# A change to a kernel

A Trainium2 kernel in Tile. Each change is traced through the code before it is run; then its result is given, and at the end why.

## The inputs

From the reference program:

~~~python
D_MODEL = 1024
BATCH = 1
SEQ = 2048
DEPTH = 1
N_MIXERS = 2
EPS = 1e-6
GLA_HEADS = 4
GLA_DK = D_MODEL // 2 // GLA_HEADS
GLA_DV = D_MODEL // GLA_HEADS
GLA_GATE_RANK = 16
GLA_GATE_TAU = 16.0
GLA_CHUNK = 64
GLA_IN = 2 * GLA_HEADS * GLA_DK + GLA_HEADS * GLA_DV + GLA_GATE_RANK + GLA_HEADS * GLA_DV
MLA_HEADS = 8
MLA_NOPE = 128
MLA_ROPE = 64
MLA_V = D_MODEL // MLA_HEADS
MLA_Q_LORA = D_MODEL // 4
MLA_KV_LORA = D_MODEL // 8
MLA_IN = MLA_Q_LORA + MLA_KV_LORA + MLA_ROPE
MLA_SCALE = (MLA_NOPE + MLA_ROPE) ** -0.5
ROPE_THETA = 10000.0
Q_BLOCK = 128
MOE_GROUPS = 8
MOE_PER_GROUP = 8
MOE_EXPERTS = MOE_GROUPS * MOE_PER_GROUP
MOE_TOPK = 2
MOE_FF = D_MODEL // 4
MOE_BLOCK = 128
kernel_name = 'hybrid_gla_mla_hier_moe'
_drawn_inputs = setup_inputs
def setup_inputs(seed: int = 0) -> dict:
    key = jax.random.key(seed)
    ks = jax.random.split(key, 24)
    f32 = jnp.float32
    n_gla = (DEPTH + N_MIXERS - 1) // N_MIXERS
    n_mla = DEPTH // N_MIXERS
    def nrm(k, shape, fan_in):
        return jax.random.normal(k, shape, f32) * (fan_in ** -0.5)
    def gain(k, shape):
        return 1.0 + 0.1 * jax.random.normal(k, shape, f32)
    x = jax.random.normal(ks[0], (BATCH, SEQ, D_MODEL), f32)
    offsets = jax.random.randint(ks[1], (BATCH, 1), 0, 4096, dtype=jnp.int32)
    positions = offsets + jnp.arange(SEQ, dtype=jnp.int32)[None, :]
    return {
        'x': x,
        'positions': positions,
        'attn_norm': gain(ks[2], (DEPTH, D_MODEL)),
        'ffn_norm': gain(ks[3], (DEPTH, D_MODEL)),
        'final_norm': gain(ks[4], (D_MODEL,)),
        'gla_w_in': nrm(ks[5], (n_gla, D_MODEL, GLA_IN), D_MODEL),
        'gla_w_gate': nrm(ks[6], (n_gla, GLA_GATE_RANK, GLA_HEADS * GLA_DK), GLA_GATE_RANK),
        'gla_b_gate': 0.1 * jax.random.normal(ks[7], (n_gla, GLA_HEADS * GLA_DK), f32),
        'gla_out_norm': gain(ks[8], (n_gla, GLA_DV)),
        'gla_w_o': nrm(ks[9], (n_gla, GLA_HEADS * GLA_DV, D_MODEL), GLA_HEADS * GLA_DV),
        'mla_w_in': nrm(ks[10], (n_mla, D_MODEL, MLA_IN), D_MODEL),
        'mla_q_norm': gain(ks[11], (n_mla, MLA_Q_LORA)),
        'mla_w_uq': nrm(ks[12], (n_mla, MLA_Q_LORA, MLA_HEADS, MLA_NOPE + MLA_ROPE), MLA_Q_LORA),
        'mla_kv_norm': gain(ks[13], (n_mla, MLA_KV_LORA)),
        'mla_w_uk': nrm(ks[14], (n_mla, MLA_KV_LORA, MLA_HEADS, MLA_NOPE), MLA_KV_LORA),
        'mla_w_uv': nrm(ks[15], (n_mla, MLA_KV_LORA, MLA_HEADS, MLA_V), MLA_KV_LORA),
        'mla_w_o': nrm(ks[16], (n_mla, MLA_HEADS * MLA_V, D_MODEL), MLA_HEADS * MLA_V),
        'moe_w_group': nrm(ks[17], (DEPTH, D_MODEL, MOE_GROUPS), D_MODEL),
        'moe_w_expert': nrm(ks[18], (DEPTH, D_MODEL, MOE_EXPERTS), D_MODEL),
        'moe_w1': nrm(ks[19], (DEPTH, MOE_EXPERTS, D_MODEL, MOE_FF), D_MODEL),
        'moe_w3': nrm(ks[20], (DEPTH, MOE_EXPERTS, D_MODEL, MOE_FF), D_MODEL),
        'moe_w2': nrm(ks[21], (DEPTH, MOE_EXPERTS, MOE_FF, D_MODEL), MOE_FF),
    }
def setup_inputs(seed=0):
    import zlib
    import numpy as np
    out = dict(_drawn_inputs(seed))
    spreads = {}
    factors = {}
    for name, (base, spread) in spreads.items():
        noise = np.random.default_rng([zlib.crc32(name.encode()), seed]).standard_normal(out[name].shape)
        drawn = base * np.exp(spread * noise) if base else spread * noise
        out[name] = __import__('jax').numpy.asarray(drawn.astype(out[name].dtype))
    for name, factor in factors.items():
        out[name] = (out[name] * factor).astype(out[name].dtype)
    return out
~~~

## The kernel

This version passes the check below. Parts that the changes do not touch are left out, as marked.

~~~python
from collections import deque
from contextlib import ExitStack
import numpy as np
import concourse.bass as bass
import concourse.tile as tile
from concourse import mybir
from concourse._compat import with_exitstack
from concourse.masks import make_identity
F32 = mybir.dt.float32
F32R = mybir.dt.float32r
BF16 = mybir.dt.bfloat16
I32 = mybir.dt.int32
U32 = mybir.dt.uint32
AF = mybir.ActivationFunctionType
OP = mybir.AluOpType
PSUM = bass.MemoryType.PSUM
DRAM = bass.MemoryType.DRAM
S = 2048
D = 1024
NT = S // 128
NK = D // 128
H = 4
DK = 128
DV = 256
RANK = 16
TAU = 16.0
EPS = 1e-6
CH = 64
MID = 32
BLK = 512
NB = S // BLK
E = 64
FF = 256
GR = 8
BIG = 1.0e30
NBIG = 30
NA = 96 + RANK
WARM = 14
W2 = 2 * D
WIDE = (9, 10)
PAIRS = 8
XBS = 3
YS = 3
MERGE = 3
CAP = 96
ROWS = CAP // 16
MORE = 128
SLOTS = CAP + MORE * ((S + 12 - CAP + MORE - 1) // MORE)
NSENT = 4 * S
ORDER = [i % GR * (E // GR) + i // GR for i in range(E)]
NTAIL = 29
LN_EXP = "natural_log_exp_and_others"
def split(nc, hi, lo, src, scale=None, eng=None):
    eng = eng or nc.vector
    if scale is None:
        nc.scalar.activation(hi, src, AF.Copy)
        eng.tensor_tensor(lo, src, hi.bitcast(F32), op=OP.subtract)
    else:
        nc.scalar.activation(hi, src, AF.Copy, scale=scale)
        eng.scalar_tensor_tensor(lo, src, scale, hi.bitcast(F32), op0=OP.mult, op1=OP.subtract)
def mm3(nc, out, x, w, start, stop):
    nc.tensor.matmul(out, x[0], w[0], start=start, stop=False)
    nc.tensor.matmul(out, x[0], w[1], start=False, stop=False)
    nc.tensor.matmul(out, x[1], w[0], start=False, stop=stop)
def rsqrt_mean(nc, pool, ssq, n, width, tag):
    v = pool.tile([128, width], F32, name=tag + "v")
    nc.vector.tensor_scalar(v, ssq, 1.0 / n, EPS, op0=OP.mult, op1=OP.add)
    y = pool.tile([128, width], F32, name=tag + "y")
    nc.scalar.activation(y, v, AF.Ln)
    nc.scalar.activation(y, y, AF.Exp, scale=-0.5)
    t = pool.tile([128, width], F32, name=tag + "t")
    nc.vector.tensor_tensor(t, y, y, op=OP.mult)
    nc.vector.tensor_tensor(t, t, v, op=OP.mult)
    nc.vector.tensor_scalar(t, t, -0.5, 1.5, op0=OP.mult, op1=OP.add)
    nc.vector.tensor_tensor(y, y, t, op=OP.mult)
    return y
def big_tile(big, dtype=F32R):
    return big.tile([128, D], dtype, name="big")
class Slots:
    def __init__(self):
        self.pools, self.owner = [], {}
    def add(self, pool, n):
        self.pools.append([pool, n])
    def tile(self, dtype=F32R):
        for p in self.pools:
            if p[1]:
                p[1] -= 1
                t = big_tile(p[0], dtype)
                self.owner[id(t)] = (p, t)
                return t
        raise AssertionError("no slot is free")
    def free(self, *tiles):
        for t in tiles:
            self.owner.pop(id(t))[0][1] += 1
    def room(self):
        return sum(p[1] for p in self.pools)
def phase_gla(tc, c, a, s, big, ep):
    nc = tc.nc
    with ExitStack() as ctx:
        one = ctx.enter_context(tc.tile_pool(name="g_one", bufs=1, side="right", reuse_waits="tile"))
        wk = ctx.enter_context(tc.tile_pool(name="g_wk", bufs=1, side="right", reuse_waits="tile"))
        vp = ctx.enter_context(tc.tile_pool(name="g_vp", bufs=6, side="right", reuse_waits="tile"))
        sm = ctx.enter_context(tc.tile_pool(name="g_sm", bufs=2, side="right", reuse_waits="tile"))
        ps = ctx.enter_context(tc.tile_pool(name="g_ps", bufs=1, space=PSUM, reuse_waits="tile"))
        ident = c["ident"]
        warm = ps.tile([128, BLK], F32, name="misc", bufs=2)
        for _ in range(11):
            nc.tensor.matmul(warm[:, 0:128], c["ones"], c["ones"], start=True, stop=True)
        g_attn = one.tile([128, NK], F32, name="g_attn")
        nc.scalar.dma_start(g_attn, a["attn_norm"].rearrange("(k p) -> p k", p=128), allow_slow_non_contiguous=True)
        WQ, WV, HT, halves = {}, {}, {}, {}
        def raw_wqk(h, j):
            r = big_tile(big, F32)
            nc.sync.dma_start(r, a["w_qk"][h, :, j * D:(j + 1) * D])
            return r
        def raw_wvr(h, j):
            r = big_tile(big, F32)
            nc.sync.dma_start(r, a["w_vr"][h, :, j * D:(j + 1) * D])
            return r
        def split_w(raw, first, width, store, h, parts=None, eng=None):
            if (h, first, width) not in halves:
                halves[h, first, width] = big_tile(big), big_tile(big)
            hi, lo = halves[h, first, width]
            for i in parts or range(D // width):
                sl = slice(i * width, (i + 1) * width)
                split(nc, hi[:, sl], lo[:, sl], raw[:, sl], g_attn[:, first + i:first + i + 1], eng)
                store[h, first + i] = (hi[:, sl], lo[:, sl])
        def raw_x(b, j):
            r = big_tile(big, F32)
            nc.sync.dma_start(r, a["xT"][b, :, j * D:(j + 1) * D])
            return r
        def split_x(b, j, raw, eng=None):
            hi, lo = big_tile(big), big_tile(big)
            split(nc, hi, lo, raw, eng=eng)
            HT[0, b, j] = (hi, lo)
        def store_x(b, j):
            hi, lo = HT[0, b, j]
            nc.sync.dma_start(s["hT"][b, j, 0], hi.bitcast(F32))
            nc.sync.dma_start(s["hT"][b, j, 1], lo.bitcast(F32))
        def load_x(h, b, j):
            hi, lo = big_tile(big), big_tile(big)
            nc.sync.dma_start(hi.bitcast(F32), s["hT"][b, j, 0])
            nc.sync.dma_start(lo.bitcast(F32), s["hT"][b, j, 1])
            HT[h, b, j] = (hi, lo)
        rx = {}
        def pieces(src, n):
            r = big_tile(big, F32)
            w = D // n
            return r, [lambda i=i: nc.sync.dma_start(r[:, i * w:(i + 1) * w], src[:, i * w:(i + 1) * w]) for i in range(n)]
        def split_half(b, j, raw, i):
            if i == 0:
                HT[0, b, j] = big_tile(big), big_tile(big)
            hi, lo = HT[0, b, j]
            sl = slice(i * BLK, (i + 1) * BLK)
            split(nc, hi[:, sl], lo[:, sl], raw[:, sl])
# ... lines 156 to 167 left out
        onorm = one.tile([128, 2], F32, name="onorm")
# ... lines 169 to 177 left out
        wg = one.tile([128, H * DK], F32R, name="wg")
        aT = one.tile([128, S], F32R, name="aT")
        nc.gpsimd.memset(aT.bitcast(F32), 1.0)
        wa = one.tile([128, NK, NA], F32R, name="wa")
        nc.gpsimd.memset(wa.bitcast(F32), 0.0)
        reset = one.tile([128, BLK], F32, name="reset")
        nc.gpsimd.memset(reset, 1.0)
        nc.gpsimd.memset(reset.rearrange("p (c i) -> p c i", i=CH)[:, :, 0:1], 0.0)
        upto = one.tile([128, 128], I32, name="upto")
        diff = one.tile([128, 128], F32, name="diff")
        nc.gpsimd.iota(diff, pattern=[[1, 128]], base=0, channel_multiplier=-1, allow_small_or_imprecise_dtypes=True)
        ATs = []
        for i in range(2):
            t = one.tile([128, 128], F32, name=f"AT{i}")
# ... lines 192 to 207 left out
        table = [LN_EXP]
        def ln_exp():
            if table[0] != LN_EXP:
                nc.scalar.preload_act_table_set(LN_EXP)
                table[0] = LN_EXP
        rs2 = one.tile([128, NT], F32, name="rs2")
        rsh = one.tile([128, NT], F32, name="rsh")
        DG = {}
        XS = {}
        def load_stats(b, t):
            XS[b, t] = sm.tile([128, D], F32, name="xs") if b else big_tile(big, F32)
            nc.sync.dma_start(XS[b, t], a["x"][b * BLK + t * 128:b * BLK + (t + 1) * 128, :])
        def square(b, t):
            if t == 0:
                XS[b] = sm.tile([128, 4], F32, name="xssq")
            if b == 0 and t > 1:
                nc.vector.scalar_tensor_tensor(XS[b, t], XS[b, t], 1.0, XS[b, t], op0=OP.mult, op1=OP.mult,
                                               accum_out=XS[b][:, t:t + 1])
            else:
                nc.scalar.activation(XS[b, t], XS[b, t], AF.Square, accum_out=XS[b][:, t:t + 1])
        def stats(b):
            ssq = XS[b]
            ln_exp()
            r = rsqrt_mean(nc, sm, ssq, D, 4, "xr")
            sl = slice(4 * b, 4 * b + 4)
            nc.vector.tensor_tensor(rs2[:, sl], r, r, op=OP.mult)
            nc.vector.tensor_scalar(rsh[:, sl], r, 0.5, None, op0=OP.mult)
            DG[b] = one.tile([128, 4, 128], F32, name="dg")
            for t in range(4):
                nc.vector.tensor_scalar(DG[b][:, t, :], ident, r[:, t:t + 1], None, op0=OP.mult)
        PA = {}
        def proj_a(b):
            proj_a_mm(b)
            proj_a_out(b)
        def proj_a_mm(b):
            dg = DG[b]
            p = ps.tile([128, BLK], F32, name="misc", bufs=2)
            for k in range(NK):
                hi, lo = xk(0, b, k)
                nc.tensor.matmul(p[0:NA, :], wa[:, k, :], hi, start=(k == 0), stop=False)
                nc.tensor.matmul(p[0:NA, :], wa[:, k, :], lo, start=False, stop=(k == NK - 1))
            bc = ps.tile([128, BLK], F32, name="misc", bufs=2)
            for t in range(4):
                nc.tensor.matmul(bc[:, t * 128:(t + 1) * 128], c["ones"], dg[:, t, :], start=True, stop=True)
            PA[b] = p, bc
        def proj_a_out(b):
            p, bc = PA[b]
            blk = slice(b * BLK, (b + 1) * BLK)
            r = DG[b].rearrange("p t i -> p (t i)")
            nc.scalar.activation(r, bc, AF.Copy)
            nc.vector.tensor_tensor(p[0:NA, :], p[0:NA, :], r[0:NA], op=OP.mult)
            nc.scalar.activation(aT[0:NA, blk], p[0:NA, :], AF.Copy)
            lo = slice(64, 64 + RANK)
            nc.vector.tensor_tensor(aT[lo, blk], p[lo, :], aT[lo, blk].bitcast(F32), op=OP.subtract)
        def xk(h, b, k):
            hi, lo = HT[h, b, k // 2]
            sl = slice(k % 2 * BLK, (k % 2 + 1) * BLK)
            return hi[:, sl], lo[:, sl]
        Q, K, V, GT, G = {}, {}, {}, {}, {}
        def proj_qk(n, which, k0=0, k1=NK):
            h, b = divmod(n, NB)
            if k0 == 0:
                for w in which:
                    (Q, K)[w][n] = ps.tile([128, BLK], F32, name="pq" if w == 0 else "pk")
            for k in range(k0, k1):
                for w in which:
                    o = slice(w * DK, (w + 1) * DK)
                    hi, lo = WQ[h, k]
                    mm3(nc, (Q, K)[w][n], (hi[:, o], lo[:, o]), xk(h, b, k), k == 0, k == NK - 1)
        PV = {}
        def proj_vr(n, t, k0=0, k1=NK, tag="pvr"):
            h, b = divmod(n, NB)
            if k0 == 0:
                PV[n, t] = ps.tile([128, 512], F32, name=tag, bufs=2)
            sl = slice(t * 128, (t + 1) * 128)
            for k in range(k0, k1):
                hi, lo = xk(h, b, k)
                mm3(nc, PV[n, t], (hi[:, sl], lo[:, sl]), WV[h, k], k == 0, k == NK - 1)
        def proj_vr_out(n, t):
            h, b = divmod(n, NB)
            p = PV[n, t]
            col = slice(4 * b + t, 4 * b + t + 1)
            v = vp.tile([128, 2, DV], F32R, name="v")
            split(nc, v[:, 0, :], v[:, 1, :], p[:, :DV], rs2[:, col])
            V[n, t] = v
            g = vp.tile([128, DV], F32, name="gt")
            nc.scalar.activation(g, p[:, DV:], AF.Tanh, scale=rsh[:, col])
            table[0] = None
            nc.vector.scalar_tensor_tensor(g, g, 1.0, p[:, DV:], op0=OP.add, op1=OP.mult)
            GT[n, t] = g
        NC = BLK // CH
        NP = BLK // 128
        def gates(n):
            h, b = divmod(n, NB)
            z = ps.tile([128, BLK], F32, name="misc", bufs=2)
            nc.tensor.matmul(z, wg[:, h * DK:(h + 1) * DK], aT[:, b * BLK:(b + 1) * BLK], start=True, stop=True)
            t = wk.tile([128, BLK], F32, name="gt_t")
# ... lines 305 to 309 left out
            g = wk.tile([128, BLK], F32, name="gt_g")
            nc.vector.tensor_tensor_scan(g, reset, t, 0.0, OP.mult, OP.add)
            G[n] = (t, g)
        def decays(n):
# ... lines 314 to 316 left out
            qA = wk.tile([128, BLK], F32, name="qA")
            kA = wk.tile([128, BLK], F32, name="kA")
            eI = wk.tile([128, BLK], F32, name="eI")
            eS = wk.tile([128, BLK], F32, name="eS")
            dec = sm.tile([128, NC], F32, name="dec")
            dec2 = sm.tile([128, NP], F32, name="dec2")
# ... lines 323 to 332 left out
        def products(n):
            qA, kA, eI, eS, decp, dec2 = G[n]
            qX = wk.tile([128, NP, 3, CH], F32, name="qX")
            kX = wk.tile([128, NP, 3, CH], F32, name="kX")
            qI = wk.tile([128, 2, NP, 128], F32R, name="qI")
# ... lines 338 to 351 left out
        KS, AT, ST, OG, SSQ = {}, {}, {}, {}, {}
        def chunk1(n, p):
            qA, kA, qX, kX, qI, dec2 = G[n]
            m = ps.tile([128, BLK], F32, name="misc", bufs=2)
# ... lines 356 to 359 left out
            ks = sm.tile([128, 2, 128], F32R, name="ks")
# ... lines 361 to 364 left out
            at = sm.tile([128, 2, 128], F32R, name="at")
            split(nc, at[:, 0, :], at[:, 1, :], f)
            AT[n, p] = at
        def chunk2(n, p):
# ... lines 369 to 373 left out
            pd = ps.tile([128, DV], F32, name="pd")
            mm3(nc, pd, (ks[:, 0, :], ks[:, 1, :]), v2, True, True)
            po = ps.tile([128, DV], F32, name="po")
# ... lines 377 to 380 left out
            st = sm.tile([128, DV], F32, name="st")
# ... lines 382 to 385 left out
            sp = sm.tile([128, 2, DV], F32R, name="sp")
            split(nc, sp[:, 0, :], sp[:, 1, :], st)
            ST[h] = (st, sp)
            if p == 0:
                SSQ[n] = sm.tile([128, 4], F32, name="ossq")
            og = vp.tile([128, DV], F32, name="og", bufs=8)
# ... lines 392 to 394 left out
        def epi_a(n):
            b = n % NB
            sl = slice(4 * b, 4 * b + 4)
            w = sm.tile([128, 4], F32, name="orw")
            nc.vector.tensor_tensor(w, SSQ[n], rs2[:, sl], op=OP.mult)
            ln_exp()
            r = rsqrt_mean(nc, sm, w, DV, 4, "or")
            nc.vector.scalar_tensor_tensor(w, r, 0.5, rs2[:, sl], op0=OP.mult, op1=OP.mult)
            for p in range(4):
                nc.vector.tensor_scalar(OG[n, p], OG[n, p], w[:, p:p + 1], None, op0=OP.mult)
        def epi_b(n):
            h, b = divmod(n, NB)
            hi, lo = big_tile(big), big_tile(big)
            for half in range(2):
                m = ps.tile([128, BLK], F32, name="misc", bufs=2)
                for p in range(4):
                    nc.tensor.transpose(m[:, p * 128:(p + 1) * 128], OG[n, p][:, half * 128:(half + 1) * 128], ident)
                v = lambda x: x.rearrange("q (p f i) -> q p f i", p=4, f=2)[:, :, half, :]
                split(nc, v(hi), v(lo), m.rearrange("q (p i) -> q p i", i=128), onorm[:, half:half + 1])
            for i, x in enumerate((hi, lo)):
                nc.sync.dma_start(s["oT"][4 * b:4 * b + 4, i, :, h * DV:(h + 1) * DV].rearrange("t q f -> q t f"),
                                  x.bitcast(F32).rearrange("q (t f) -> q t f", f=DV))
        def init_table():
            t = big_tile(big, I32)
            v = t.rearrange("p (n w) -> p n w", w=2)
            nc.gpsimd.memset(v[:, :, 0:1], NSENT)
            nc.gpsimd.memset(v[:, :, 1:2], 0)
            left, at = SLOTS * E // 128, 0
            while left:
                n = min(left, D // 2)
                nc.sync.dma_start(s["table"][at:at + 128 * n].rearrange("(p n) w -> p n w", p=128), v[:, 0:n, :])
                left, at = left - n, at + 128 * n
        N = H * NB
        todo = deque()
        def step():
            if todo:
                for f, *args in todo.popleft():
                    f(*args)
        def push(n):
            todo.append([(chunk1, n, 0)])
            for p in range(3):
                todo.append([(chunk2, n, p), (chunk1, n, p + 1)])
            todo.append([(chunk2, n, 3)])
        pool = nc.gpsimd
        def raws(b, js):
            rx.update({(b, j): raw_x(b, j) for j in js})
        def steps(k):
            for _ in range(k):
                step()
# ... lines 444 to 695 left out
        pm = {0: [ps.tile([128, 512], F32, name=t) for t in ("pq", "pk")],
              1: [ps.tile([128, 512], F32, name="pvr", bufs=2) for _ in range(2)]}
# ... lines 698 to 715 left out
class OutProj:
    def __init__(self, tc, a, s, slots):
        self.nc, self.a, self.s, self.slots = tc.nc, a, s, slots
        self.raw, self.w, self.o, self.x1 = {}, {}, {}, {}
    def raw_wo(self, ks):
        for k in ks:
            self.raw[k] = self.slots.tile(F32)
            self.nc.sync.dma_start(self.raw[k], self.a["w_o"][k * 128:(k + 1) * 128, :])
    def split_wo(self, ks, eng=None):
        for k in ks:
            self.w[k] = self.slots.tile(), self.slots.tile()
            split(self.nc, *self.w[k], self.raw[k], eng=eng)
            self.slots.free(self.raw[k])
    def load_o(self, t):
        self.o[t] = self.slots.tile(), self.slots.tile()
        for i, x in enumerate(self.o[t]):
            self.nc.sync.dma_start(x.bitcast(F32), self.s["oT"][t, i])
    def load_x(self, t):
        self.x1[t] = self.slots.tile(F32)
        self.nc.sync.dma_start(self.x1[t], self.a["x"][t * 128:(t + 1) * 128, :])
    def mm(self, pm, t, k0, k1):
        hi, lo = self.o[t]
        for k in range(k0, k1):
            sl = slice(k * 128, (k + 1) * 128)
            whi, wlo = self.w[k]
            for xo, w in ((hi, whi), (hi, wlo), (lo, whi)):
                for i in range(2):
                    self.nc.tensor.matmul(pm[i], xo[:, sl], w[:, i * 512:(i + 1) * 512],
                                          start=(k == 0 and w is whi and xo is hi), stop=(k == NK - 1 and xo is lo))
            if t == NT - 1:
# ... lines 746 to 748 left out
    def add(self, pm, t):
        for i in range(2):
            sl = slice(i * 512, (i + 1) * 512)
            self.nc.vector.tensor_tensor(self.x1[t][:, sl], pm[i], self.x1[t][:, sl], op=OP.add)
def phase_out(tc, c, a, s, slots, ep, ex, one):
    nc = tc.nc
    with ExitStack() as ctx:
        sm = ctx.enter_context(tc.tile_pool(name="r_sm", bufs=2, side="right", reuse_waits="tile"))
        ps = ctx.enter_context(tc.tile_pool(name="r_ps", bufs=1, space=PSUM, reuse_waits="tile"))
        ident = c["ident"]
        wr = one.tile([128, NK, GR + E], F32, name="wr")
        nc.scalar.dma_start(wr, a["w_router"].rearrange("(k p) r -> p k r", p=128))
        gcol = one.tile([128, NK], F32, name="gcol")
        nc.scalar.dma_start(gcol, a["ffn_norm"].rearrange("(k p) -> p k", p=128), allow_slow_non_contiguous=True)
        gff = slots.tile(F32)
        nc.sync.dma_start(gff, bass.AP(tensor=a["ffn_norm"].tensor, offset=a["ffn_norm"].offset, ap=[[0, 128], [1, D]]))
        iota = one.tile([128, 128], F32, name="iota")
        nc.gpsimd.iota(iota, pattern=[[1, 128]], base=0, channel_multiplier=0, allow_small_or_imprecise_dtypes=True)
        slot = one.tile([128, CAP], F32, name="slot")
        nc.gpsimd.iota(slot.rearrange("p (a b) -> p a b", b=ROWS), pattern=[[1, 16], [16, ROWS]], base=0, channel_multiplier=0,
                       allow_small_or_imprecise_dtypes=True)
        diff = one.tile([128, 128], F32, name="rdiff")
        nc.gpsimd.iota(diff, pattern=[[1, 128]], base=0, channel_multiplier=-1, allow_small_or_imprecise_dtypes=True)
        before = one.tile([128, 128], BF16, name="before")
        nc.gpsimd.tensor_scalar(before, diff, 0.0, None, op0=OP.is_gt)
        ones = one.tile([128, 128], BF16, name="onesb")
        nc.gpsimd.memset(ones, 1.0)
        seen = one.tile([128, E], BF16, name="seen")
        nc.gpsimd.memset(seen, 0.0)
        first = one.tile([1, E], F32, name="first")
        nc.gpsimd.iota(first.rearrange("p (a b c) -> p a b c", a=GR // 4, b=4), pattern=[[0, GR // 4], [4, 4], [0, E // GR]], base=0,
                       channel_multiplier=0, allow_small_or_imprecise_dtypes=True)
        nc.gpsimd.tensor_copy(seen[0:1, :], first)
        ent = one.tile([128, NT, 2, 2], I32, name="ent")
        nc.gpsimd.iota(ent[:, :, :, 0], pattern=[[128, NT], [0, 2]], base=0, channel_multiplier=1)
        spacer = one.tile([1, 1], F32, name="spacer")
        scat = []
        nc.scalar.preload_act_table_set(LN_EXP)
        PM, X, LG, HT, R = {}, {}, {}, {}, {}
        def out_proj(t, k0, k1):
            if k0 == 0:
                PM[t] = [ps.tile([128, 512], F32, name=f"pm{i}", bufs=2) for i in range(2)]
            ep.mm(PM[t], t, k0, k1)
        def add(t):
            if t in PM:
                ep.add(PM[t], t)
        def stat(t):
            h = slots.tile(F32)
            ssq = sm.tile([128, 1], F32, name="ssq")
            nc.scalar.activation(h, ep.x1[t], AF.Square, accum_out=ssq)
            X[t] = (h, rsqrt_mean(nc, sm, ssq, D, 1, "r"))
        def store(t):
            nc.sync.dma_start(s["X"][t * 128:(t + 1) * 128, :], ep.x1[t])
        def finish(t):
            add(t)
            stat(t)
            store(t)
        def norm(t):
            h, r = X[t]
            nc.vector.scalar_tensor_tensor(h, ep.x1[t], r, gff, op0=OP.mult, op1=OP.mult)
            nc.sync.dma_start(s["h"][t * 128:(t + 1) * 128, :], h)
            slots.free(h, ep.x1[t])
        def transpose(t):
            hT = slots.tile(F32)
            for i in range(2):
                p = ps.tile([128, 512], F32, name="ptr", bufs=2)
                for k in range(4):
                    kk = 4 * i + k
                    nc.tensor.transpose(p[:, k * 128:(k + 1) * 128], ep.x1[t][:, kk * 128:(kk + 1) * 128], ident)
                nc.scalar.activation(hT[:, i * 512:(i + 1) * 512], p, AF.Copy)
            HT[t] = hT
        def logits(t):
            pl = ps.tile([128, 2 * E], F32, name="pl")[:, 0:GR + E]
            for k in range(NK):
                nc.tensor.matmul(pl, HT[t][:, k * 128:(k + 1) * 128], wr[:, k, :], start=(k == 0), stop=(k == NK - 1))
            LG[t] = sm.tile([128, GR + E], F32, name="lg")
            nc.vector.tensor_scalar(LG[t], pl, X[t][1], None, op0=OP.mult)
            slots.free(HT[t])
        def choose(t):
            lg = LG[t]
            mx = sm.tile([128, 2, 8], F32, name="mx")
            gi = sm.tile([128, 8], U32, name="gi")
            nc.vector.max(mx[:, 0, :], lg[:, 0:GR])
            nc.vector.max_index(gi, mx[:, 0, :], lg[:, 0:GR])
            gif = sm.tile([128, 1], F32, name="gif")
            nc.vector.tensor_copy(gif, gi[:, 0:1])
            pen = sm.tile([128, GR], F32, name="pen")
            nc.vector.tensor_scalar(pen, iota[:, :GR], gif, None, op0=OP.is_equal)
            nc.vector.tensor_scalar(pen, pen, 2 * BIG, -BIG, op0=OP.mult, op1=OP.add)
            le = sm.tile([128, E], F32, name="le")
            nc.vector.tensor_tensor(le.rearrange("p (g e) -> p g e", g=GR),
                                    lg[:, GR:].rearrange("p (g e) -> p g e", g=GR),
                                    pen[:, :, None].to_broadcast([128, GR, E // GR]), op=OP.min)
            ei = sm.tile([128, 8], U32, name="ei")
            nc.vector.max(mx[:, 1, :], le)
            neg = sm.tile([128, 2], F32, name="neg")
            nc.vector.tensor_scalar(neg, mx[:, :, 0], -1.0, None, op0=OP.mult)
            nc.vector.max_index(ei, mx[:, 1, :], le)
            ef = sm.tile([128, 2], F32, name="ef")
            nc.vector.tensor_copy(ef, ei[:, 0:2])
            oh = sm.tile([128, 2, E], BF16, name="oh")
            for i in range(2):
                nc.vector.tensor_scalar(oh[:, i, :], iota[:, :E], ef[:, i:i + 1], None, op0=OP.is_equal)
            m = sm.tile([128, E], BF16, name="m")
            nc.vector.tensor_tensor(m, oh[:, 0, :], oh[:, 1, :], op=OP.add)
            R[t] = (m, oh, ef, mx, neg)
        def weigh(t):
            mx, neg = R[t][3:]
            lg = LG[t]
            ex = sm.tile([128, 2, 8], F32, name="ex")
            sums = sm.tile([128, 2], F32, name="sums")
            nc.scalar.activation(ex[:, 0, :], lg[:, 0:GR], AF.Exp, bias=neg[:, 0:1], accum_out=sums[:, 0:1])
            nc.scalar.activation(ex[:, 1, :], mx[:, 1, :], AF.Exp, bias=neg[:, 1:2], accum_out=sums[:, 1:2])
            rc = sm.tile([128, 3], F32, name="rc")
            nc.vector.reciprocal(rc[:, 0:2], sums)
            p = sm.tile([128, 3], F32, name="p")
            nc.vector.tensor_scalar(p[:, 0:2], ex[:, 1, 0:2], rc[:, 1:2], None, op0=OP.mult)
            nc.vector.tensor_tensor(p[:, 2:3], p[:, 0:1], p[:, 1:2], op=OP.add)
            nc.vector.reciprocal(rc[:, 2:3], p[:, 2:3])
            nc.vector.tensor_scalar(ent[:, t, :, 1].bitcast(F32), p[:, 0:2], rc[:, 2:3], rc[:, 0:1], op0=OP.mult, op1=OP.mult)
        def place(t):
            address(t, rank(t))
            put(t)
        def rank(t):
            m, oh = R[t][:2]
            pr = ps.tile([128, 2 * E], F32, name="prk")[:, 0:E]
            nc.tensor.matmul(pr, before, m, start=True, stop=False)
            nc.tensor.matmul(pr, ones, seen, start=False, stop=True)
            pos = sm.tile([128, 2], F32, name="pos")
            pj = sm.tile([128, E], F32, name="pj")
            for i in range(2):
                nc.vector.scalar_tensor_tensor(pj, pr, 1.0, oh[:, i, :], op0=OP.mult, op1=OP.mult,
                                               accum_out=pos[:, i:i + 1])
            return pos
        ADDR = {}
        def address(t, pos):
            m, ef = R[t][0], R[t][2]
            ADDR[t] = one.tile([128, 2], I32, name=f"addr{t}") if t >= NT - MERGE else sm.tile([128, 2], I32, name="addr")
            nc.vector.scalar_tensor_tensor(ADDR[t], pos, float(E), ef, op0=OP.mult, op1=OP.add)
            nc.vector.tensor_tensor(seen, seen, m, op=OP.add)
        def put(t):
            addr = ADDR[t]
            for i in range(2):
                nc.gpsimd.memset(spacer, 0.0)
                st = nc.gpsimd.indirect_dma_start(
                    out=s["table"], out_offset=bass.IndirectOffsetOnAxis(ap=addr[:, i:i + 1], axis=0),
                    in_=ent[:, t, i, :], in_offset=None)
                for o in scat:
                    tc.declare_no_dep(st.ins, o.ins, reason="every slot is written once")
                scat.append(st)
        MG = {}
        def part(t, pos):
            oh = R[t][1]
            both = slots.tile(F32)
            rhs = both[:, 0:4 * E].rearrange("p (i w e) -> p i w e", i=2, w=2)
            at = both[:, 4 * E:4 * E + 2 * CAP].rearrange("p (i c) -> p i c", i=2)
            for i in range(2):
                nc.vector.tensor_scalar(at[:, i, :], slot, pos[:, i:i + 1], None, op0=OP.is_equal)
                for w, v in enumerate((gone[:, t - NT + MERGE:t - NT + MERGE + 1], ent[:, t, i, 1:2].bitcast(F32))):
                    nc.scalar.activation(rhs[:, i, w, :], oh[:, i, :], AF.Copy, scale=v)
            MG[t] = both, at, rhs
        def merge(p, ts):
            for t in ts:
                both, at, rhs = MG[t]
                for i in range(2):
                    nc.tensor.matmul(p[0:CAP], at[:, i, :], rhs[:, i].rearrange("p w e -> p (w e)"),
                                     start=(t == NT - MERGE and i == 0), stop=(t == NT - 1 and i == 1))
                slots.free(both)
        def merged(p, early):
            nc.vector.tensor_tensor(s["tok"], p[0:CAP, 0:E], early[:, :, 0], op=OP.add)
            nc.vector.tensor_tensor(s["gate"], p[0:CAP, E:], early[:, :, 1].bitcast(F32), op=OP.add)
        s["tok"] = one.tile([CAP, E], I32, name="tok")
        s["gate"] = one.tile([CAP, E], F32, name="gate")
        gone = one.tile([128, MERGE], F32, name="gone")
        nc.gpsimd.iota(gone, pattern=[[128, MERGE]], base=S - 128 * MERGE - NSENT, channel_multiplier=1, allow_small_or_imprecise_dtypes=True)
        for t in (2, 3):
            ep.load_o(t)
            ep.load_x(t)
        L = NT - 1
        early = one.tile([CAP, E, 2], I32, name="early")
        nc.vector.tensor_tensor(wr, wr, gcol[:, :, None].to_broadcast([128, NK, GR + E]), op=OP.mult)
        for t in range(2):
            finish(t)
# ... lines 932 to 964 left out
        for b in range(ROWS):
            nc.sync.dma_start(early[b:CAP:ROWS], s["table"].rearrange("(p e) w -> p e w", e=E)[16 * b:16 * (b + 1)])
# ... lines 967 to 972 left out
        hs = slots.tile(F32)
# ... lines 974 to 976 left out
        logits(L)
        nc.scalar.activation(hs, hs, AF.Copy, scale=X[L][1])
        last = ps.tile([128, 2 * E], F32, name="pl")
        address(L - 1, pos)
        nc.sync.dma_start(s["h"][L * 128:(L + 1) * 128, :], hs)
        store(L)
        slots.free(hs, ep.x1[L])
# ... lines 984 to 988 left out
        merge(last, (L,))
        merged(last, early)
        address(L, pos)
        pc = ps.tile([128, 2 * E], F32, name="pl")[:, 0:E]
        nc.tensor.matmul(pc, ones, seen, start=True, stop=True)
        nc.vector.tensor_copy(s["counts"], pc)
        def rest():
            for t in range(NT - MERGE, NT):
                put(t)
        return rest
class Experts:
    def __init__(self, tc, a):
        self.nc, self.a = tc.nc, a
        self.slots, self.n = deque(), 0
        self.raw, self.w = {}, {}
        order = []
        for e in range(E + 1):
            order += [(e, 0), (e, 1), (e - 1, 2)]
        self.order = [x for x in order if 0 <= x[0] < E]
        self.fetched = self.done = 0
    def add(self, pool, n):
        self.slots.extend([pool] * n)
        self.n += n
    def tile(self, dtype):
        p = self.slots.popleft()
        return p.tile([128, W2], dtype, name="wide"), p
    def fetch(self, most):
        while self.fetched < len(self.order) and self.fetched - self.done < most:
            e, j = self.order[self.fetched]
            self.fetched += 1
            self.raw[e, j] = self.tile(F32)
            self.nc.sync.dma_start(self.raw[e, j][0], self.a["w_moe"][ORDER[e], j])
    def split(self, e, j, late=None):
        r, p = self.raw.pop((e, j))
        (hi, ph), (lo, pl) = self.tile(F32R), self.tile(F32R)
        self.nc.scalar.activation(hi, r, AF.Copy)
        if late:
            late()
        self.nc.vector.tensor_tensor(lo, r, hi.bitcast(F32), op=OP.subtract)
        self.done += 1
        self.slots.append(p)
        self.w[e, j] = hi, lo, (ph, pl)
    def use(self, e, j):
        hi, lo, pools = self.w.pop((e, j))
        self.slots.extend(pools)
        return hi, lo
def phase_moe(tc, c, a, s, ex, plan, rest):
    nc = tc.nc
    with ExitStack() as ctx:
        wk = ctx.enter_context(tc.tile_pool(name="m_wk", bufs=2, side="right", reuse_waits="tile"))
        ps = ctx.enter_context(tc.tile_pool(name="m_ps", bufs=1, space=PSUM, reuse_waits="tile"))
        left = ctx.enter_context(tc.tile_pool(name="wide_l", bufs=WIDE[1], side="left", reuse_waits="tile"))
        xp = ctx.enter_context(tc.tile_pool(name="m_x", bufs=1, side="left", reuse_waits="tile"))
        ex.add(left, WIDE[1])
        ident = c["ident"]
        tok = s["tok"]
        xbs = [xp.tile([128, D], F32, name=f"xb{i}") for i in range(XBS)]
        spacer = wk.tile([1, 2], F32, name="spacer2", bufs=1)
        scat = []
        XT, HID, UP, HT, PD, Y = {}, {}, {}, {}, {}, {}
        def gather(e):
            if e >= E:
                return
            if e < XBS:
                nc.gpsimd.memset(xbs[e][0:CAP, :], 0.0)
            nc.gpsimd.indirect_dma_start(
                out=xbs[e % XBS][0:CAP, :], out_offset=None, in_=s["h"],
                in_offset=bass.IndirectOffsetOnAxis(ap=tok[:, ORDER[e]:ORDER[e] + 1], axis=0),
                bounds_check=S - 1, oob_is_err=False)
        def xtrans(e):
            if e >= E:
                return
            p = ps.tile([128, NK, 128], F32, name="ptr")
            x = xbs[e % XBS]
            for k in range(NK):
                nc.tensor.transpose(p[:, k, 0:CAP], x[0:CAP, k * 128:(k + 1) * 128], ident[0:CAP, 0:CAP])
            hi, lo = (xp.tile([128, NK, CAP], F32R, name=n, bufs=2) for n in ("xhi", "xlo"))
            split(nc, hi, lo, p[:, :, 0:CAP])
            XT[e] = hi, lo
        def up(e, j):
            if j == 0:
                UP[e] = ps.tile([128, 512], F32, name="pu", bufs=2)
            hi, lo = XT[e]
            whi, wlo = ex.use(e, j)
            for i in range(4):
                k = 4 * j + i
                ws = slice(i * 512, (i + 1) * 512)
                mm3(nc, UP[e][0:CAP, :], (hi[:, k, :], lo[:, k, :]), (whi[:, ws], wlo[:, ws]), k == 0, k == NK - 1)
        def act(e):
            g = wk.tile([128, FF], F32, name="sg", bufs=1)
            nc.scalar.activation(g[0:CAP], UP[e][0:CAP, 0:FF], AF.Silu)
            HID[e] = wk.tile([128, FF], F32, name="hid")
            nc.vector.tensor_tensor(HID[e][0:CAP], g[0:CAP], UP[e][0:CAP, FF:], op=OP.mult)
        def htrans(e):
            p = ps.tile([128, 2, 128], F32, name="pht")
            for k in range(2):
                nc.tensor.transpose(p[:, k, 0:CAP], HID[e][0:CAP, k * 128:(k + 1) * 128], ident[0:CAP, 0:CAP])
            ht = wk.tile([128, 2, 2, 128], F32R, name="ht", bufs=1)
            split(nc, ht[:, 0, :, 0:CAP], ht[:, 1, :, 0:CAP], p[:, :, 0:CAP])
            HT[e] = ht
        def down_mm(e):
            PD[e] = ps.tile([128, D], F32, name="pd")
            ht, (whi, wlo) = HT[e], ex.use(e, 2)
            for k in range(2):
                for i in range(2):
                    ws = slice(k * D + i * 512, k * D + (i + 1) * 512)
                    mm3(nc, PD[e][0:CAP, i * 512:(i + 1) * 512], (ht[:, 0, k, 0:CAP], ht[:, 1, k, 0:CAP]),
                        (whi[:, ws], wlo[:, ws]), k == 0, k == 1)
        def down(e):
            Y[e] = xp.tile([128, D], F32, name="y", bufs=YS)
            nc.scalar.activation(Y[e][0:CAP, :], PD[e][0:CAP, :], AF.Copy, scale=s["gate"][:, ORDER[e]:ORDER[e] + 1])
        def scatter(e):
            st = nc.gpsimd.indirect_dma_start(
                out=s["X"], out_offset=bass.IndirectOffsetOnAxis(ap=tok[:, ORDER[e]:ORDER[e] + 1], axis=0),
                in_=Y[e][0:CAP, :], in_offset=None, bounds_check=S - 1, oob_is_err=False, compute_op=OP.add)
            for i, o in enumerate(scat):
                if i % GR != e % GR:
                    tc.declare_no_dep(st.ins, o.ins, reason="experts of different groups share no token")
            scat.append(st)
        def after_gathers():
            nc.gpsimd.memset(spacer[:, 0:1], 0.0)
            nc.vector.tensor_copy(spacer[:, 1:2], spacer[:, 0:1])
        warm = ps.tile([128, 512], F32, name="pu", bufs=2)
# ... lines 1112 to 1115 left out
        for _ in range(WARM):
            nc.tensor.matmul(warm[:, 0:128], ident, ident, start=True, stop=True)
        ex.split(0, 1)
        gather(2)
        rest()
        xtrans(0)
        gather(XBS)
        for e in range(E + 1):
            live = e < E
# ... lines 1125 to 1131 left out
            xtrans(e + 1)
            gather(e + 1 + XBS)
            if e + 1 < E:
                ex.split(e + 1, 0)
# ... lines 1136 to 1151 left out
def plan_more(tc, s, one):
    nc = tc.nc
    ci = one.tile([128, E], I32, name="ci")
    nc.vector.tensor_scalar(ci, s["counts"], float(MORE - 1 - CAP), None, op0=OP.add)
    nc.vector.tensor_single_scalar(ci, ci, 7, op=OP.arith_shift_right)
    more = one.tile([128, E], F32, name="more")
    nc.vector.tensor_copy(more, ci)
    on = one.tile([128, E], F32, name="on")
    nc.vector.memset(on, 1.0)
    end = one.tile([128, E], F32, name="end")
    nc.vector.tensor_tensor_scan(end, on, more, 0.0, OP.mult, OP.add)
    row = one.tile([128, 1], F32, name="row")
    nc.gpsimd.iota(row, pattern=[[0, 1]], base=0, channel_multiplier=1, allow_small_or_imprecise_dtypes=True)
    past = one.tile([128, E], F32, name="past")
    acc = one.tile([128, 2], F32, name="acc")
    junk = one.tile([128, E], F32, name="junk")
    nc.vector.tensor_scalar(past, end, row, None, op0=OP.is_le)
    nc.vector.scalar_tensor_tensor(junk, past, 1.0, on, op0=OP.mult, op1=OP.mult, accum_out=acc[:, 0:1])
    nc.vector.scalar_tensor_tensor(junk, past, 1.0, more, op0=OP.mult, op1=OP.mult, accum_out=acc[:, 1:2])
    todo = one.tile([128, 2], I32, name="todo")
# ... lines 1172 to 1174 left out
    tl = one.tile([1, 256], I32, name="tl")
    nc.sync.dma_start(tl, s["todo"].rearrange("(o p) w -> o (p w)", o=1))
    total = one.tile([1, 1], I32, name="total")
    nc.vector.tensor_copy(total, end[0:1, E - 1:E])
    tab = one.tile([128, 2], I32, name="tab")
    return tl, total, tab
def phase_more(tc, c, a, s, slots):
    nc = tc.nc
    with ExitStack() as ctx:
        ps = ctx.enter_context(tc.tile_pool(name="o_ps", bufs=1, space=PSUM, reuse_waits="tile"))
        ident = c["ident"]
        tl, total, tab = s["plan"]
        w = [slots.tile(F32) for _ in range(6)]
        x, xt, y, small = own = [slots.tile(F32) for _ in range(4)]
# ... lines 1189 to 1191 left out
        with tc.For_i(0, n, 1) as i:
            SP = [mybir.EngineType.SP]
# ... lines 1194 to 1202 left out
            for j in range(2):
                p = ps.tile([128, 512], F32, name="p", bufs=2)
# ... lines 1205 to 1207 left out
            pu = ps.tile([128, 512], F32, name="pu")
# ... lines 1209 to 1213 left out
            p = ps.tile([128, 256], F32, name="pt")
# ... lines 1215 to 1217 left out
            for j in range(2):
                p = ps.tile([128, 512], F32, name="p", bufs=2)
# ... lines 1220 to 1227 left out
def phase_tail(tc, c, a, s, slots, gf):
    nc = tc.nc
    GRP = 4
    with ExitStack() as ctx:
        sm = ctx.enter_context(tc.tile_pool(name="t_sm", bufs=2, side="right", reuse_waits="tile"))
        junk = [slots.tile(F32) for _ in range(2)]
        X, SS, R = {}, {}, {}
        def load(t):
            X[t] = slots.tile(F32)
            nc.sync.dma_start(X[t], s["X"][t * 128:(t + 1) * 128, :])
        def square(t):
            if t % GRP == 0:
                SS[t // GRP] = sm.tile([128, GRP], F32, name="ssq")
            nc.scalar.activation(junk[t % 2], X[t], AF.Square, accum_out=SS[t // GRP][:, t % GRP:t % GRP + 1])
        def root(g):
            v = sm.tile([128, GRP], F32, name="v")
            nc.vector.tensor_scalar(v, SS[g], 1.0 / D, EPS, op0=OP.mult, op1=OP.add)
            y = sm.tile([128, GRP], F32, name="r")
            nc.scalar.activation(y, v, AF.Ln)
            nc.scalar.activation(y, y, AF.Exp, scale=-0.5)
            R[g] = v, y
        def refine(g):
            v, y = R[g]
            u = sm.tile([128, GRP], F32, name="u")
            nc.vector.tensor_tensor(u, y, y, op=OP.mult)
            nc.vector.tensor_tensor(u, u, v, op=OP.mult)
            nc.vector.tensor_scalar(u, u, -0.5, 1.5, op0=OP.mult, op1=OP.add)
            nc.vector.tensor_tensor(y, y, u, op=OP.mult)
        def norm(t):
            g, i = divmod(t, GRP)
            nc.vector.scalar_tensor_tensor(X[t], X[t], R[g][1][:, i:i + 1], gf, op0=OP.mult, op1=OP.mult)
            nc.sync.dma_start(a["out"][t * 128:(t + 1) * 128, :], X[t])
        NG = NT // GRP
# ... lines 1261 to 1279 left out
def trunk(ctx, tc, a):
    nc = tc.nc
    dram = ctx.enter_context(tc.tile_pool(name="dram", bufs=1, space=DRAM))
    s = {
        "hT": dram.tile([NB, NK // 2, 2, 128, D], F32, name="s_hT"),
        "oT": dram.tile([NT, 2, 128, D], F32, name="s_oT"),
        "h": dram.tile([S, D], F32, name="s_h"),
        "table": dram.tile([SLOTS * E, 2], I32, name="s_table"),
        "todo": dram.tile([128, 2], I32, name="s_todo"),
        "X": dram.tile([S, D], F32, name="s_X"),
    }
    consts = ctx.enter_context(tc.tile_pool(name="consts", bufs=1))
    ctx.enter_context(tc.manual_schedule())
    c = {"ident": consts.tile([128, 128], F32, name="ident"), "ones": consts.tile([128, 128], F32, name="ones")}
    nc.vector.memset(c["ones"], 1.0)
    make_identity(nc, c["ident"])
    s["counts"] = consts.tile([128, E], F32, name="counts")
    nc.scalar.preload_act_table_set(LN_EXP)
    plan = one = right = None
    with ExitStack() as main:
        big = main.enter_context(tc.tile_pool(name="bigs", bufs=NBIG, side="left"))
# ... lines 1301 to 1304 left out
        plan = ctx.enter_context(tc.tile_pool(name="plan", bufs=1, side="right", reuse_waits="tile"))
        one = ctx.enter_context(tc.tile_pool(name="r_one", bufs=1, side="right", reuse_waits="tile"))
        right = ctx.enter_context(tc.tile_pool(name="wide_r", bufs=WIDE[0], side="right", reuse_waits="tile"))
# ... lines 1308 to 1311 left out
    with ExitStack() as main:
        big = main.enter_context(tc.tile_pool(name="tails", bufs=NTAIL, side="left", reuse_waits="tile"))
        slots = Slots()
        slots.add(big, NTAIL)
        gf = slots.tile(F32)
# ... lines 1317 to 1327 left out
    def heads(m):
        return m.reshape(NK, 128, H, -1).transpose(2, 1, 0, 3).reshape(H, 128, -1)
# ... lines 1330 to 1341 left out
def kernel(**inputs):
    import concourse.bacc as bacc
    from concourse.bass_utils import run_bass_kernel_spmd
    nc = bacc.Bacc("TRN2", target_bir_lowering=False, num_devices=1)
    arrays = layout(inputs)
    a = {n: nc.dram_tensor(n, v.shape, mybir.dt.from_np(v.dtype), kind="ExternalInput").ap() for n, v in arrays.items()}
    a["out"] = nc.dram_tensor("out", (S, D), F32, kind="ExternalOutput").ap()
    with tile.TileContext(nc) as tc:
        trunk(tc, a)
    r = run_bass_kernel_spmd(nc, [arrays], core_ids=[0])
    return np.asarray(r.results[0]["out"]).reshape(1, S, D)
~~~

## The check

Each version is built for the chip and then run in the instruction-level simulator with its race detector on. The run must end, and the outputs must be finite and agree with the reference within bounds. A version can fail by a data race, a semaphore race, a deadlock, NaN or inf, wrong values, a read of memory that it has not written, or a refusal by the build. The simulator fills memory that was never written with NaN and refuses most reads of bytes that still belong to an earlier tile. Tile gives a tile its slot at its first write; tiles of one tag take their slots in the order in which the code first writes them, while other ready work may be reordered; a deadlock over slots is found when the kernel is built. The race detector takes semaphore waits and drains, with what follows from them, as order. Queue order serves between TensorE's matmuls and transposes, except in the row-tile case below; on another engine it does not order a compute instruction's write after an earlier compute instruction's read, whatever the distance. It also counts as data races, when nothing orders them, two engines on one PSUM bank and 32-partition quadrant, reads included; two matmuls from different row tiles of one tiling mode into one bank and quadrant; and two Pool instructions in which different Q7 cores both read or both write the same 16 partitions, the cores being counted from each operand's start partition. A wait on an engine's compute instruction covers its earlier compute instructions. Most reads of SBUF or PSUM bytes last written under another tensor's name are refused, padding included.

## Change 1, to the kernel above

~~~diff
--- before.py
+++ after.py
@@ -43,7 +43,8 @@
 YS = 3
 MERGE = 3
 CAP = 96
-ROWS = CAP // 16
+DEAL = [(w, (0, 16, 32, 56)[w]) for w in range(4)] + [(64 + w, (8, 24, 40, 48)[w]) for w in range(4)]
+DEAL += [(32 + w, 64 + 8 * w) for w in range(4)]
 MORE = 128
 SLOTS = CAP + MORE * ((S + 12 - CAP + MORE - 1) // MORE)
 NSENT = 4 * S
@@ -764,9 +765,10 @@
         nc.sync.dma_start(gff, bass.AP(tensor=a["ffn_norm"].tensor, offset=a["ffn_norm"].offset, ap=[[0, 128], [1, D]]))
         iota = one.tile([128, 128], F32, name="iota")
         nc.gpsimd.iota(iota, pattern=[[1, 128]], base=0, channel_multiplier=0, allow_small_or_imprecise_dtypes=True)
-        slot = one.tile([128, CAP], F32, name="slot")
-        nc.gpsimd.iota(slot.rearrange("p (a b) -> p a b", b=ROWS), pattern=[[1, 16], [16, ROWS]], base=0, channel_multiplier=0,
-                       allow_small_or_imprecise_dtypes=True)
+        slot = one.tile([128, 128], F32, name="slot")
+        nc.gpsimd.memset(slot[:, CAP:], -1.0)
+        for row, at in DEAL:
+            nc.gpsimd.iota(slot[:, row:row + 32:4], pattern=[[1, 8]], base=at, channel_multiplier=0, allow_small_or_imprecise_dtypes=True)
         diff = one.tile([128, 128], F32, name="rdiff")
         nc.gpsimd.iota(diff, pattern=[[1, 128]], base=0, channel_multiplier=-1, allow_small_or_imprecise_dtypes=True)
         before = one.tile([128, 128], BF16, name="before")
@@ -776,7 +778,7 @@
         seen = one.tile([128, E], BF16, name="seen")
         nc.gpsimd.memset(seen, 0.0)
         first = one.tile([1, E], F32, name="first")
-        nc.gpsimd.iota(first.rearrange("p (a b c) -> p a b c", a=GR // 4, b=4), pattern=[[0, GR // 4], [4, 4], [0, E // GR]], base=0,
+        nc.gpsimd.iota(first.rearrange("p (a b) -> p a b", a=GR), pattern=[[1, GR], [0, E // GR]], base=0,
                        channel_multiplier=0, allow_small_or_imprecise_dtypes=True)
         nc.gpsimd.tensor_copy(seen[0:1, :], first)
         ent = one.tile([128, NT, 2, 2], I32, name="ent")
@@ -901,7 +903,7 @@
             oh = R[t][1]
             both = slots.tile(F32)
             rhs = both[:, 0:4 * E].rearrange("p (i w e) -> p i w e", i=2, w=2)
-            at = both[:, 4 * E:4 * E + 2 * CAP].rearrange("p (i c) -> p i c", i=2)
+            at = both[:, 4 * E:4 * E + 2 * 128].rearrange("p (i c) -> p i c", i=2)
             for i in range(2):
                 nc.vector.tensor_scalar(at[:, i, :], slot, pos[:, i:i + 1], None, op0=OP.is_equal)
                 for w, v in enumerate((gone[:, t - NT + MERGE:t - NT + MERGE + 1], ent[:, t, i, 1:2].bitcast(F32))):
@@ -911,21 +913,23 @@
             for t in ts:
                 both, at, rhs = MG[t]
                 for i in range(2):
-                    nc.tensor.matmul(p[0:CAP], at[:, i, :], rhs[:, i].rearrange("p w e -> p (w e)"),
+                    nc.tensor.matmul(p, at[:, i, :], rhs[:, i].rearrange("p w e -> p (w e)"),
                                      start=(t == NT - MERGE and i == 0), stop=(t == NT - 1 and i == 1))
                 slots.free(both)
         def merged(p, early):
-            nc.vector.tensor_tensor(s["tok"], p[0:CAP, 0:E], early[:, :, 0], op=OP.add)
-            nc.vector.tensor_tensor(s["gate"], p[0:CAP, E:], early[:, :, 1].bitcast(F32), op=OP.add)
-        s["tok"] = one.tile([CAP, E], I32, name="tok")
-        s["gate"] = one.tile([CAP, E], F32, name="gate")
+            nc.vector.tensor_tensor(s["tok"], p[:, 0:E], early[:, :, 0], op=OP.add)
+            nc.vector.tensor_tensor(s["gate"], p[:, E:], early[:, :, 1].bitcast(F32), op=OP.add)
+        s["tok"] = one.tile([128, E], I32, name="tok")
+        s["gate"] = one.tile([128, E], F32, name="gate")
         gone = one.tile([128, MERGE], F32, name="gone")
         nc.gpsimd.iota(gone, pattern=[[128, MERGE]], base=S - 128 * MERGE - NSENT, channel_multiplier=1, allow_small_or_imprecise_dtypes=True)
         for t in (2, 3):
             ep.load_o(t)
             ep.load_x(t)
         L = NT - 1
-        early = one.tile([CAP, E, 2], I32, name="early")
+        early = one.tile([128, E, 2], I32, name="early")
+        nc.gpsimd.memset(early[CAP:, :, 0], NSENT)
+        nc.gpsimd.memset(early[CAP:, :, 1], 0)
         nc.vector.tensor_tensor(wr, wr, gcol[:, :, None].to_broadcast([128, NK, GR + E]), op=OP.mult)
         for t in range(2):
             finish(t)
@@ -962,8 +966,8 @@
         logits(L - 1)
         choose(L - 1)
         out_proj(L, 6, NK)
-        for b in range(ROWS):
-            nc.sync.dma_start(early[b:CAP:ROWS], s["table"].rearrange("(p e) w -> p e w", e=E)[16 * b:16 * (b + 1)])
+        for row, at in DEAL:
+            nc.sync.dma_start(early[row:row + 32:4], s["table"].rearrange("(p e) w -> p e w", e=E)[at:at + 8])
         add(L)
         weigh(L - 1)
         address(L - 2, pos)
@@ -1043,6 +1047,7 @@
         ident = c["ident"]
         tok = s["tok"]
         xbs = [xp.tile([128, D], F32, name=f"xb{i}") for i in range(XBS)]
+        ys = [xp.tile([128, D], F32, name=f"y{i}") for i in range(YS)]
         spacer = wk.tile([1, 2], F32, name="spacer2", bufs=1)
         scat = []
         XT, HID, UP, HT, PD, Y = {}, {}, {}, {}, {}, {}
@@ -1052,7 +1057,7 @@
             if e < XBS:
                 nc.gpsimd.memset(xbs[e][0:CAP, :], 0.0)
             nc.gpsimd.indirect_dma_start(
-                out=xbs[e % XBS][0:CAP, :], out_offset=None, in_=s["h"],
+                out=xbs[e % XBS], out_offset=None, in_=s["h"],
                 in_offset=bass.IndirectOffsetOnAxis(ap=tok[:, ORDER[e]:ORDER[e] + 1], axis=0),
                 bounds_check=S - 1, oob_is_err=False)
         def xtrans(e):
@@ -1095,12 +1100,12 @@
                     mm3(nc, PD[e][0:CAP, i * 512:(i + 1) * 512], (ht[:, 0, k, 0:CAP], ht[:, 1, k, 0:CAP]),
                         (whi[:, ws], wlo[:, ws]), k == 0, k == 1)
         def down(e):
-            Y[e] = xp.tile([128, D], F32, name="y", bufs=YS)
-            nc.scalar.activation(Y[e][0:CAP, :], PD[e][0:CAP, :], AF.Copy, scale=s["gate"][:, ORDER[e]:ORDER[e] + 1])
+            Y[e] = ys[e % YS]
+            nc.scalar.activation(Y[e][0:CAP, :], PD[e][0:CAP, :], AF.Copy, scale=s["gate"][0:CAP, ORDER[e]:ORDER[e] + 1])
         def scatter(e):
             st = nc.gpsimd.indirect_dma_start(
                 out=s["X"], out_offset=bass.IndirectOffsetOnAxis(ap=tok[:, ORDER[e]:ORDER[e] + 1], axis=0),
-                in_=Y[e][0:CAP, :], in_offset=None, bounds_check=S - 1, oob_is_err=False, compute_op=OP.add)
+                in_=Y[e], in_offset=None, bounds_check=S - 1, oob_is_err=False, compute_op=OP.add)
             for i, o in enumerate(scat):
                 if i % GR != e % GR:
                     tc.declare_no_dep(st.ins, o.ins, reason="experts of different groups share no token")
@@ -1118,6 +1123,8 @@
         ex.split(0, 1)
         gather(2)
         rest()
+        for y in ys:
+            nc.gpsimd.memset(y[CAP:, :], 0.0)
         xtrans(0)
         gather(XBS)
         for e in range(E + 1):
~~~

### Trace

1. The diff, hunk by hunk.
- Constants: `ROWS` is replaced by `DEAL`, twelve pairs (row, at).
- `slot` grows from [128, 96] to [128, 128]; a Pool memset writes -1 to columns 96..127, then twelve strided iotas follow.
- `first`: the per-group start rank changes from 0, 4, 8, 12, 0, 4, 8, 12 to 0..7.
- `part`: `at` widens to 2 × 128 columns of `both`.
- `merge`, `merged`: the output covers 128 partitions of PSUM tile `p`; `tok` and `gate` become [128, E].
- `early` becomes [128, E, 2]; two Pool memsets write partitions 96..127.
- The `early` loads: twelve SP DMAs of 8 partitions at partition step 4.
- `ys`: three named [128, D] tiles replace tag "y" with `bufs=YS`.
- `gather` names all 128 partitions of `xbs`.
- `down` uses `ys[e % YS]` and `gate[0:CAP]`; `scatter` names all 128 partitions of `Y[e]`.
- Three Pool memsets of `y[CAP:, :]` follow `rest()`.

2. Does `DEAL` cover each row and each slot once? The pairs are (0,0), (1,16), (2,32), (3,56), (64,8), (65,24), (66,40), (67,48), (32,64), (33,72), (34,80), (35,88). `row:row + 32:4` has 8 elements. Row 0 gives 0, 4, ..., 28; row 3 gives 3, ..., 31; rows 64..67 fill 64..95, and row 67 ends at 95; rows 32..35 fill 32..63. The values of `at`, sorted, are 0, 8, ..., 88, each of width 8, so slots 0..95 appear once. The map is a bijection of 0..95.

3. Do `slot` and `early` agree? The iota writes `slot[:, row + 4j] = at + j`; the DMA puts table row `at + j` on partition `row + 4j`. In `merge`, column c of `at` is output partition c. Rank 17 is column 1 + 4 = 5 in `slot`, and table row 17 lands on partition 5. Rank 95 is column 35 + 28 = 63 and partition 63. The two maps match. Columns 96..127 hold -1, which no `pos` equals, so `at` is 0 there and `p[96:128]` is written with zeros.

4. Shapes and PSUM. `both` uses columns 0..255 for `rhs` and 256..511 for `at`, within 1024. `slot` and `at[:, i, :]` are both [128, 128]. `last` is [128, 2E] = 128 fp32 columns, 512 bytes of one bank; `start=(t == NT - MERGE and i == 0)` now clears four quadrants, and all six matmuls (t = 13, 14, 15) write all four. The call sites of the first `merge` are left out.

5. Rows 96..127 of `tok` and `gate`: 0 + NSENT = 8192 and 0 + 0.0. Both memsets are traced before `merged`, which reads them, and they touch other partitions than the DMAs (0..95). 8192 exceeds `bounds_check=S - 1`, the same sentinel that `init_table` writes.

6. Does the new `first` break a bound? The largest start rank is 7, below the 12 in `SLOTS`. `counts` includes it as before, so `plan_more` sees count + offset, and the unused low ranks stay at NSENT. bf16 holds 0..7 exactly. Nothing downstream in the printed lines assumes multiples of 4.

7. The `early` DMAs: dim 0 steps four partitions, later dims stay in the row, 512 contiguous bytes each. The Trainium skill (DMA: Bandwidth & Descriptors) says the partition comes from dim 0 only and warns of partition steps in later dims; none occurs here. The twelve destinations are disjoint.

8. The Pool memsets at start partition 96, with their neighbours. The check counts cores from each operand's start partition. `early[CAP:, :, 0]` covers 32 partitions from 96, so partitions 96..111 count as core 0 and 112..127 as core 1. The second memset starts at 96 too: same cores, no conflict between them. An earlier Pool write over all 128 partitions, such as the iota on `gone` directly before, writes 96..111 with core 6 and 112..127 with core 7. The rule speaks of the same 16 partitions, and different counted cores write them. Between them stand `load_o` and `load_x`, which are SP DMAs. No data dependency links `gone` and `early`, so no printed line orders the pair. The Trainium skill (GPSIMD Engine Reference) warns that consecutive Pool instructions are no barrier between cores. Whether the builder adds a wait for this case, and whether the rule needs shared bytes, the printed lines do not show. The pair touches different tensors; this is a possible race, not a proven one. The `y[CAP:, :]` memsets follow `spacer` memsets on partition 0 only and, earlier, `xbs[e][0:CAP]` memsets on partitions 0..95, which do not reach 96.

9. `gather` at 128 rows. `xbs[e][0:CAP]` is zeroed for e = 0, 1, 2; rows 96..127 are named as destination only, with skipped indices. `xtrans` reads `x[0:CAP, ...]`, so the unwritten rows are never read. `tok[:, ...]` has 128 rows, matching the destination.

10. `scatter` reads all of `Y[e]`. Rows 0..95 come from `down(e)`, rows 96..127 from `memset(y[CAP:, :], 0.0)`, traced before the expert loop, under the names y0..y2. Trip e = 0 uses y0, e = 3 uses y0 again, e = 63 uses y0. The call order in the loop is left out.

11. Does losing the tag rotation lose a wait? Before, a fresh "y" tile waited for the release of the tile three back. Now `down(3)` writes y0 after `scatter(0)` read it; this is one tile, and Tile tracks the write after read on it. The next question is `declare_no_dep(st.ins, o.ins)`: it removes edges between scatters only. Scatters 0 and 3 both read y0, and the ScalarE write between them keeps its own edges to both. Scatters of one group (e and e + 8) keep their edge on `s["X"]`. If `scatter(e)` were traced after `down(e + 3)`, values would be wrong; the calls are left out, so that the order holds is likely, not shown.

12. Space. `slot` grows by 128 bytes per partition; `tok`, `gate` and `early` gain partitions, not bytes. `ys` takes 3 × 4 KiB, as tag "y" did. The total cannot be formed.

13. Weighing. The maps agree, shapes fit, every new read has a writer under its name, and no fault is certain. The one open suspicion is step 8, the Pool memsets counted from partition 96 beside whole-width Pool writes, which concern other tensors. The riskiest new access that closes is the 128-row read in `scatter`, closed by `nc.gpsimd.memset(y[CAP:, :], 0.0)`. The forecast is a pass, with a data race as the likeliest alternative.

Verdict before the run: it passes the check (chance of passing: 66 in 100).

### Result

The version passed the check. It also gave the right result on a Trainium2 chip.

## Why change 1 passed

A near version read memory that it had not written, or went out of bounds:

~~~text
RuntimeError: Attempt to read data for sbuf tensor y_9602 (id: 1538) accessed memory that's potentially conflicting with
  - big_6838 (line 79, id: 1030)
~~~

From that version to this one:

~~~diff
--- before.py
+++ after.py
@@ -1048,4 +1048,5 @@
         tok = s["tok"]
         xbs = [xp.tile([128, D], F32, name=f"xb{i}") for i in range(XBS)]
+        ys = [xp.tile([128, D], F32, name=f"y{i}") for i in range(YS)]
         spacer = wk.tile([1, 2], F32, name="spacer2", bufs=1)
         scat = []
@@ -1100,5 +1101,5 @@
                         (whi[:, ws], wlo[:, ws]), k == 0, k == 1)
         def down(e):
-            Y[e] = xp.tile([128, D], F32, name="y", bufs=YS)
+            Y[e] = ys[e % YS]
             nc.scalar.activation(Y[e][0:CAP, :], PD[e][0:CAP, :], AF.Copy, scale=s["gate"][0:CAP, ORDER[e]:ORDER[e] + 1])
         def scatter(e):
@@ -1123,4 +1124,6 @@
         gather(2)
         rest()
+        for y in ys:
+            nc.gpsimd.memset(y[CAP:, :], 0.0)
         xtrans(0)
         gather(XBS)
~~~

The weak place is the widened source of `scatter`: `in_=Y[e]` names all 128 partitions, while `down` writes only `Y[e][0:CAP, :]`, rows 0..95. The deciding rule comes from the check: most reads of SBUF or PSUM bytes last written under another tensor's name are refused, padding included. The near version kept `xp.tile([128, D], F32, name="y", bufs=YS)`, so each expert got a new tile whose rows 96..127 no instruction wrote under its name. The message names a read of `y_9602` against `big_6838`, a tile from `big_tile` that held those bytes earlier. It does not name the instruction; the only printed reader of `Y[e]` is the scatter, so that is the likely one.

Two edits close this. `ys` makes three tiles that keep their names through all 64 experts, and `nc.gpsimd.memset(y[CAP:, :], 0.0)` writes their 32 spare rows once, ahead of the expert loop. The kernel before the change also had the rotating "y" tile; `in_=Y[e][0:CAP, :]` protected it. The indices of rows 96..127 are NSENT = 8192, above `bounds_check=S - 1` = 2047, so the stale rows would likely have been dropped on a chip (not run). The gather names 128 rows as destination only, and `xtrans` reads `x[0:CAP, ...]`.

The trace in hindsight. Step 10 decided it: it found a writer for rows 96..127 of `Y[e]` under the same name, the very line the near version lacked. Step 8's doubt about Pool memsets starting at partition 96 beside the `gone` iota is settled for the simulator: the passing version has those lines and no race was reported; the run does not show whether a builder wait or the separate tensors account for it. Step 11's doubt is settled by the right values. Steps 4 and 10 rested partly on left-out call sites, and step 11 took the order of `scatter(e)` and `down(e + 3)`, whose calls are left out, as likely.

To carry over. When a change widens the source of an indirect scatter beyond the rows its producer writes, check that the extra rows are written under that tile's own name, even where the bounds check skips their indices. A tile drawn anew from a tag on each trip carries no such write over from an earlier tile.
